# A change to a kernel

A Trainium2 kernel in raw Bass. Each change is traced through the code before it is run; then its result is given, and at the end why.

## The inputs

From the reference program:

~~~python
D_MODEL = 1024
BATCH = 1
SEQ = 1024
DEPTH = 1
CHUNK = 64
HEAD_DIM = 64
PLE_DIM = 256
EPS = 1e-6
A_HEADS = 8
A_KV_HEADS = 2
A_GROUP = A_HEADS // A_KV_HEADS
A_WINDOW = 128
A_BAND_CHUNKS = A_WINDOW // CHUNK
A_WIDTH = A_HEADS * HEAD_DIM
A_QKV = (A_HEADS + 2 * A_KV_HEADS) * HEAD_DIM
B_HEADS = 16
B_HEAD_DIM = 64
B_WIDTH = B_HEADS * B_HEAD_DIM
B_GROUPS = 2
B_STATE = 128
B_CONV = 4
B_XBC = B_WIDTH + 2 * B_GROUPS * B_STATE
B_IN = B_WIDTH + B_XBC + B_HEADS
C_HEADS = 8
C_WIDTH = C_HEADS * HEAD_DIM
C_LEFT_CHUNKS = 8
C_BAND_CHUNKS = C_LEFT_CHUNKS + 1
C_REL_FUTURE = CHUNK - 1
C_REL_PAST = 256
C_REL_SIZE = C_REL_FUTURE + C_REL_PAST + 1
C_QKV = 3 * C_WIDTH
MIX_WIDTH = A_WIDTH + B_WIDTH + C_WIDTH
IN_WIDTH = A_QKV + B_IN + C_QKV
PEER_HEADS = 8
PEER_KEYS = 128
PEER_EXPERTS = PEER_KEYS * PEER_KEYS
PEER_KEY_DIM = 256
PEER_TOPK = 16
PEER_TOKEN_BLOCK = 128
kernel_name = "hybrid_stream_swa_ssd_chunkrel_peer"
~~~

The reference program's inputs, by name, type and shape:

~~~text
x: float32 [1, 1024, 1024]
p: float32 [1, 1, 1024, 256]
mix_norm: float32 [1, 1024]
w_in: float32 [1, 1024, 4880]
a_q_norm: float32 [1, 64]
a_k_norm: float32 [1, 64]
a_sinks: float32 [1, 8]
a_out_norm: float32 [1, 512]
b_conv_w: float32 [1, 4, 1536]
b_conv_b: float32 [1, 1536]
b_dt_bias: float32 [1, 16]
b_a_log: float32 [1, 16]
b_d: float32 [1, 16]
b_out_norm: float32 [1, 1024]
c_q_norm: float32 [1, 64]
c_k_norm: float32 [1, 64]
c_rel_bias: float32 [1, 8, 320]
c_out_norm: float32 [1, 512]
w_out: float32 [1, 2048, 1024]
ffn_norm: float32 [1, 1024]
peer_w_query: float32 [1, 1024, 2048]
peer_sub_keys: float32 [1, 8, 2, 128, 128]
peer_u: float32 [1, 16384, 1024]
peer_v: float32 [1, 16384, 1024]
ple_norm: float32 [1, 1024]
ple_w_gate: float32 [1, 1024, 1024]
ple_w_proj: float32 [1, 256, 1024]
~~~

## The kernel

This version passes the check below. Parts that the changes do not touch are left out, as marked.

~~~python
from contextlib import ExitStack
import numpy as np
import concourse.bass as bass
from concourse import mybir
F32 = mybir.dt.float32
U32 = mybir.dt.uint32
ALU = mybir.AluOpType
ACT = mybir.ActivationFunctionType
AX = mybir.AxisListType
P = 128
SEQ, D = 1024, 1024
TILES = SEQ // P
DCH = D // P
CHUNK, HD = 64, 64
EPS = 1e-6
NEG = -1e30
A_HEADS, A_KV = 8, 2
A_WIDTH, A_QKV = 512, 768
A_PAIRS = A_HEADS // 2
B_WIDTH, B_HEADS, B_GROUPS, B_CONV = 1024, 16, 2, 4
B_HALF = B_WIDTH // B_GROUPS
B_XBC = 1536
XCH = B_XBC // P
# ... lines 24 to 32 left out
GT = 2
GROUPS = TILES // GT
NG = GT * P
RW, UNIT, WCH = 3, 512, 4
RU, RV, Q = 7, 9, 4
STEPS = P // Q
MORE_U, MORE_V = 4, 4
KEPT = 2
GROW_U, GROW_V = 742, 702
# ... lines 42 to 48 left out
LAST = TILES - 1
QUERY_UNITS = 4
LATER = dict(PE=0, ACT=0, DVE=0, SP=0)
# ... lines 52 to 58 stand in the diff
        self.eng, self.sem, self.n = eng, sem, 0
    def link(self, ins):
        self.n += 1
        ins.then_inc(self.sem, 1)
        self.eng.wait_ge(self.sem, self.n)
def blend(*lists):
    at = [((i + 0.5) / len(steps), n, i) for n, steps in enumerate(lists) for i in range(len(steps))]
# ... lines 66 to 68 left out
def tiles_of(g):
    return range(g * GT, g * GT + GT)
# ... lines 71 to 76 left out
    for n, (_, t) in enumerate(c_items(g, half)):
# ... lines 78 to 98 left out
def projected_steps(g):
    turn = lambda kind: [("c_turn", t, kind) for t in tiles_of(g)]
# ... lines 101 to 112 left out
    for half in range(2):
# ... lines 114 to 116 left out
        for u, parts in enumerate(units):
# ... lines 118 to 135 left out
def scan_steps(t):
    halves = lambda kind: [(kind, t, c) for c in range(B_GROUPS)]
# ... lines 138 to 147 left out
def own_o(t, *parts):
    steps = [("o1", t, c, part) for c, part in parts or o_order(t // GT)[6 if t >= GT else 2:]]
    if t >= GT:
        return steps
    return [st for step in steps for st in [step] + [("o_add", *step[1:3])] * (step[3] == 3)]
def query_steps(g, units):
    out = []
# ... lines 155 to 161 stand in the diff
            out = out[:-2] + [("n1", g + 1)] + out[-2:]
        if u == QUERY_UNITS - 1 and g + 1 < GROUPS:
            out = out[:-2] + [("n1_r", g + 1)] + out[-2:]
        out += [(st, t, u) for st in ("q_t", "q_s") for t in tiles_of(g)]
    return out
def front_steps(g):
    out = [] if g else [("n1", g), ("n1_r", g)]
    out += [("n1_t", t, half) for t in tiles_of(g) for half in range(2)]
# ... lines 170 to 176 left out
    first, second = (scan_steps(t) for t in tiles_of(g))
    gates = [("z_gate", t) for t in tiles_of(g)]
    turned = [[("y_t", "b", t, half) for half in range(2)] for t in tiles_of(g)]
    mixed = [("y_t", which, t, 0) for which in "ac" for t in tiles_of(g)]
    if g == 0:
        beside = blend([[step] for step in c[2:]], [silu + z[1:2], first[:1] + z[2:3]])
# ... lines 183 to 194 stand in the diff
def turned_norm(t):
    return [("n2_t", t, half) for half in range(2)]
def first_tile():
# ... lines 198 to 211 stand in the diff
def norm_no(t):
    return t if t < GT else GT - 1 + t // GT
PACE = dict(n1=0.2, n1_r=0.2, n1_t=1.2, p=4.7, a_k=0.7, a_turn=1.2, c_turn=1.2, a_s=0.9, a_t=1.2, a_v=0.9, c_s=1.2, c_u=1.2, c_v=0.9, x=3.7,
            dt=1.8, cs=0.4, z=4.7, zh=4.7, y_n=9.0, b_seg=1.4, b_turn=1.2, b_cb=1.0, b_off=4.0, b_diag=3.5, b_state=0.6, y_t=1.2, b_n=12.0, o=4.7, n2=4.0, o1=1.8, p1=1.8,
            n2_t=1.2, q_t=1.2, q_s=1.2)
# ... lines 217 to 247 left out
    return step[0] not in ("g_in", "g_p", "g_ple")
# ... lines 249 to 257 left out
def beside_slots():
# ... lines 259 to 263 left out
        for step in steps:
            put(n, step)
    for i, step in enumerate(late):
        put(18 + 8 * i // len(late), step)
    for g, (begin, end) in zip(range(1, GROUPS), FRONT_SPANS):
        steps = front_steps(g) + query_steps(g, range(QUERY_UNITS))
        cost = np.cumsum([PACE.get(st[0], 0.2) for st in steps])
        n, first, last = begin, slot_time(begin), slot_time(end)
        for step, c in zip(steps, cost):
# ... lines 273 to 280 left out
        for i, step in enumerate(gate_steps(t)):
            put(n + (4 if n < SEQ else 6) * i, step)
    for i, step in enumerate(step for step in gate_steps(LAST) if not needs_sum(step)):
        put(SLOTS - 24 + 4 * i, step)
    return todo
def whole_program(later):
    out, todo = before_slots(), beside_slots()
    for n in range(SLOTS):
# ... lines 289 to 295 stand in the diff
        return [n - early]
    return [n - BEHIND] if n >= BEHIND + RV else []
# ... lines 298 to 300 left out
class BankPlan:
    def __init__(self):
        self.filled, self.copied, self.banks, self.used = {}, {}, {}, {}
        self.last, self.held, self.turn = {}, {}, 0
    def take(self, key, pool, width, copies, counted=True, hold=False):
        free = [b for b in pool if b not in self.held.values()]
        places = [(b,) for b in free] if width == 1 else [(b, b + 1) for b in free if b % 2 == 0 and b + 1 in free]
        place = min(places, key=lambda banks: (max(self.used.get(b, -1) for b in banks), banks))
        name = "b" + "".join(str(b) for b in place)
        waits = sorted({self.last[b] for b in place if b in self.last})
        begin = self.copied.get(name, 0)
        self.banks[key] = Bank(name, self.filled.get(name, 0), waits, begin, begin + copies)
        self.filled[name] = self.filled.get(name, 0) + counted
        self.copied[name] = begin + copies
        self.turn += 1
        for b in place:
            self.last[b] = (name, begin + copies)
            self.used[b] = self.turn
            if hold:
                self.held[key, b] = b
# ... lines 321 to 324 left out
def plan_banks():
    plan = BankPlan()
    copies_of = dict(akv=3, aq=2, ck=2, cq=2, cv=1)
    singles = dict(n1_t=1, a_k=GT, a_turn=1, c_turn=1, a_t=1, c_u=1, x=3, z=1, dt=1, b_turn=2, b_cb=2, b_off=1, b_diag=1,
# ... lines 329 to 334 left out
    for n, step in order:
# ... lines 336 to 374 left out
        elif kind in ("a_s", "c_s"):
# ... lines 376 to 386 left out
        elif kind == "c_o":
            plan.release(("c_out", at[0], at[1]))
        elif kind in ("g_mm", "g_ple") and at[1] == 0:
# ... lines 390 to 396 stand in the diff
            at_un = sorted({plan.last[b] for b in (6, 7) if b in plan.last})
    return plan, at_acc, at_un
# ... lines 399 to 404 left out
class Trunk:
    def __init__(self, nc, ctx, io):
# ... lines 407 to 409 left out
        plan, self.acc_before, self.un_before = plan_banks()
# ... lines 411 to 416 left out
        self.ps = ctx.enter_context(nc.psum_tensor("ps", [P, 8, 512], F32))
# ... lines 418 to 421 left out
        HB = GT * B_HEADS
        self.ident = sb("ident", [P, P])
        self.tri = sb("tri", [P, P])
# ... lines 425 to 431 stand in the diff
        self.hist = sb("hist", [P, XCH, B_CONV - 1])
        self.dist = sb("dist", [P, 2 * P])
# ... lines 434 to 437 left out
        self.gain_row = sb("gain_row", [P, D])
        self.front = sb("front", [P, 26118])
# ... lines 440 to 460 left out
        self.uT = cut(6144, 2048).rearrange("p (c n) -> p c n", n=NG)
# ... lines 462 to 464 left out
        in_yT = lambda at, n: cut(8192 + at, n)
        arena = lambda at, n: cut(18432 + at, n)
        self.x_in = in_yT(2048, 2048).rearrange("p (b n) -> p b n", n=D)
        self.a_logits = in_yT(0, 1024).rearrange("p (b s n) -> p b s n", b=2, s=2)
        self.pT_a = in_yT(1024, 1024).rearrange("p (b k n) -> p b k n", b=2, n=P)
        self.a_bias = in_yT(2048, 2048).rearrange("p (h n) -> p h n", n=2 * P)
# ... lines 471 to 477 stand in the diff
        self.qT_a = arena(0, 1024).rearrange("p (a n) -> p a n", n=NG)
        self.third_logits = arena(0, C_KEYS)
        self.qT_c = arena(1024, 1024).rearrange("p (a n) -> p a n", n=NG)
# ... lines 481 to 488 left out
        self.raw = arena(7168, 518).rearrange("p (b n) -> p b n", n=NG + B_CONV - 1)
        self.junk = arena(7168, 512)
        self.y_b = arena(2048, 2048).rearrange("p (t n) -> p t n", n=B_WIDTH)
# ... lines 492 to 498 stand in the diff
        self.ext = in_yT(320, C_NEAR + P)[0:C_HEADS]
        self.neg = in_yT(1216, 512)
        self.wg = cut(0, 8192).rearrange("p (c n) -> p c n", n=D)
# ... lines 502 to 514 left out
        self.rs = sb("rs", [P, TILES])
# ... lines 516 to 527 left out
        self.halves = sb("halves", [P, 2, TOPK])
# ... lines 529 to 540 left out
        self.after = dram("after", (SEQ, D))
# ... lines 542 to 565 left out
        self.filled = {p: sem(f"filled_{p}") for p in used}
        self.copied = {p: sem(f"copied_{p}") for p in used}
# ... lines 568 to 575 left out
        (self.consts_in, self.row_in, self.tile_here, self.tile_held, self.h_out, self.scores_taken, self.consts_made, self.a_dist, self.ext_made,
         self.ext_out, self.skew_out, self.skew_cut, self.far_made, self.a_bias_full, self.sub_here, self.rows_ready,
         self.qk_ready, self.sink_turned, self.zeroed, self.steps_made, self.row_gain_in, self.act_link, self.dve_link, self.w_free, self.n1_root,
         self.n1_rs, self.xn_full, self.sq_sum, self.rooted, self.hn_full, self.a_p_full, self.se_full, self.se_exp,
# ... lines 580 to 586 stand in the diff
            "consts_in row_in tile_here tile_held h_out scores_taken consts_made a_dist ext_made "
            "ext_out skew_out skew_cut far_made a_bias_full sub_here rows_ready "
            "qk_ready sink_turned zeroed steps_made row_gain_in act_link dve_link w_free n1_root "
            "n1_rs xn_full sq_sum rooted hn_full a_p_full se_full se_exp "
# ... lines 591 to 597 stand in the diff
    def const_parts(self):
        at, parts = 0, []
        for n in CONSTS.values():
            parts.append(self.consts[:, at:at + n])
            at += n
        return parts
    def u_slot(self, n):
        if n < GROW_U:
            return self.u_ring[:, n % RU, :], self.u_in[n % RU], n // RU * 16 + 16
        turn, slot = divmod(n - GROW_U, RU + MORE_U)
# ... lines 608 to 610 left out
    def h_of(self, t):
        return self.tile_io[:, t, :] if t < GT else self.h[:, t % GT, :]
# ... lines 613 to 631 left out
    def v_slot(self, n):
        if n < GROW_V:
            return self.v_ring[:, n % RV, :], self.v_in[n % RV], n // RV * 16 + 16
        turn, slot = divmod(n - GROW_V, RV + MORE_V)
# ... lines 636 to 638 left out
def sync_program(nc, sp, k, io):
    x = io["x"][0]
    rows = lambda ap, t: ap[t * P:(t + 1) * P, :]
    pitch = C_NEAR + P
    every = k.c_bias_all.rearrange("q (h m) -> q h m", h=C_HEADS)
    def filled(key):
        b = k.bank[key]
        sp.wait_ge(k.filled[b.place], b.n + 1)
    def copied(key):
        b = k.bank[key]
        sp.wait_ge(k.copied[b.place], b.done)
# ... lines 650 to 685 left out
    def repeat_bias_rows():
        sp.wait_ge(k.ext_out, 32)
        sp.dma_start(k.skew.rearrange("h (q m) -> h q m", q=P), k.ext_rows.unsqueeze(1).broadcast_to([C_HEADS, P, pitch])).then_inc(k.skew_out, 16)
# ... lines 689 to 694 left out
    def before_out(g):
# ... lines 696 to 699 left out
        for lt in range(GT):
            sp.dma_start(k.h_of(g * GT + lt), rows(x, g * GT + lt)).then_inc(k.h_in[lt], 16)
        if g == 0:
            sp.dma_start(k.gain_row[:], io["ffn_norm"][0].partition_broadcast(P)).then_inc(k.row_gain_in, 16)
# ... lines 704 to 710 stand in the diff
                filled(("o", g, 1, lt))
            for t in tiles_of(g + 1):
# ... lines 713 to 717 left out
    def stream_in(t):
# ... lines 719 to 723 left out
        sp.dma_start(k.tile_io[:, t % 2, :], rows(k.stream, t)).then_inc(k.tile_here, 16)
    def gate_weights():
        for lt in range(GT):
# ... lines 727 to 729 left out
    def gate_tile(t):
        if t:
            filled(("g_p", t - 1))
        sp.dma_start(k.p_tok, rows(io["p"][0, 0], t)).then_inc(k.p_in, 16)
        if t < LAST - KEPT:
# ... lines 735 to 737 left out
            sp.dma_start(k.hg[:, t % 2, :], rows(k.after, t)).then_inc(k.hg_in[t % 2], 16)
# ... lines 739 to 743 left out
        for half in range(2):
# ... lines 745 to 747 left out
    for step in whole_program(LATER["SP"]):
# ... lines 749 to 800 left out
        for turn in k.block_end.get(step, ()):
# ... lines 802 to 808 left out
    fill.link(nc.gpsimd.affine_select(out=k.ident[:], in_=k.ident[:], compare_op=ALU.not_equal, fill=1.0, base=0,
                                      pattern=[[-1, P]], channel_multiplier=1))
    fill.link(nc.gpsimd.memset(k.tri[:], 1.0))
    fill.link(nc.gpsimd.affine_select(out=k.tri[:], in_=k.tri[:], compare_op=ALU.is_ge, fill=0.0, base=0,
                                      pattern=[[1, P]], channel_multiplier=-1))
# ... lines 814 to 825 left out
        for lt in range(GT):
# ... lines 827 to 838 left out
        row, here, _ = k.u_slot(n)
# ... lines 840 to 851 left out
        row, here, _ = k.v_slot(n)
# ... lines 853 to 860 left out
def scalar_program(nc, act, k):
    chain = Chain(act, k.act_link)
    act_fn = nc.scalar.activation
    def filled(key):
        b = k.bank[key]
        act.wait_ge(k.filled[b.place], b.n + 1)
        return b, k.place[b.place], k.copied[b.place]
    def copied(key):
        b = k.bank[key]
        act.wait_ge(k.copied[b.place], b.done)
    def root(mean, width):
        return act_fn(mean, mean, ACT.Sqrt, bias=k.eps[:, 0:1], scale=1.0 / width)
# ... lines 873 to 878 left out
        for lt in range(GT):
# ... lines 880 to 883 left out
    def n1_scale(g):
        for lt in range(GT):
            act.wait_ge(k.n1_rs, GT * g + lt + 1)
            act_fn(k.xn[:, lt, :], k.x_in[:, lt, :], ACT.Copy, scale=k.ms[:, lt:lt + 1]).then_inc(k.xn_full, 1)
    def a_bias(g):
# ... lines 889 to 891 left out
        for i in range(A_HEADS):
            slope = float(np.float32(2.0 ** (-8.0 * (i + 1) / A_HEADS)))
            act_fn(k.a_bias[:, i, :], k.dist[:], ACT.Copy, scale=slope).then_inc(k.a_bias_full, 1)
    def squares(g, unit, lt, src, n, copied_):
# ... lines 896 to 898 left out
        act_fn(k.sq[:, o % 2, 0:n], src, ACT.Square).then_inc(copied_, 1)
    def project(g, unit, half):
        if half == 0:
            return
        for lt, t in enumerate(tiles_of(g)):
            _, ps, copied_ = filled(("p", g, unit, lt))
            if unit == "akv":
                squares(g, unit, lt, ps[:, 0:P], P, copied_)
                act_fn(k.kn_a[:, lt, :], ps[:, 0:P], ACT.Copy).then_inc(copied_, 1)
                act_fn(k.v_a[:, t % 3, :], ps[:, P:2 * P], ACT.Copy).then_inc(copied_, 1)
            elif unit == "aq":
                squares(g, unit, lt, ps, UNIT, copied_)
                act_fn(k.qn_a[:, lt].rearrange("p a s d -> p s a d"), ps.rearrange("p (s a d) -> p s a d", s=2, d=HD),
                       ACT.Copy).then_inc(copied_, 1)
            elif unit == "cv":
                act_fn(k.v_c[:, t % 6, :], ps, ACT.Copy).then_inc(copied_, 1)
            elif unit in ("ck", "cq"):
# ... lines 916 to 926 stand in the diff
        at, n = dict(a=(0, 20), ck=(20, 16), cq=(36, 16))[kind]
        root(k.hm[:, at:at + n], HD).then_inc(k.rooted, 1)
    def gains():
        act.wait_ge(k.qk_ready, 2)
    def a_k(g):
        if g == 0:
            gains()
        _, ps, copied_ = filled(("a_k", g))
        for lt, t in enumerate(tiles_of(g)):
            act_fn(k.kT_a[:, t % 3, :], ps[:, lt * P:(lt + 1) * P], ACT.Copy, scale=k.qk_gain[:, 1:2]).then_inc(copied_, 1)
    def a_turn(t):
        _, ps, copied_ = filled(("a_turn", t))
        lt = t % GT
        act_fn(k.qT_a[:, :, lt * P:(lt + 1) * P], ps.rearrange("p (a n) -> p a n", n=P), ACT.Copy, scale=k.qk_gain[:, 0:1]).then_inc(copied_, 1)
    def c_turn(t, kind):
        _, ps, copied_ = filled(("c_turn", t, kind))
        lt = t % GT
        dst, gain = ((k.kT_c[:, :, t % 6, :], k.qk_gain[:, 3:4]) if kind == "ck" else
                     (k.qT_c[:, :, lt * P:(lt + 1) * P], k.qk_gain[:, 2:3]))
        act_fn(dst, ps.rearrange("p (a n) -> p a n", n=P), ACT.Copy, scale=gain).then_inc(copied_, 1)
    def a_s(t, p):
        o, lt = t * A_PAIRS + p, t % GT
        n = min(t + 1, 2) * P
        copied(("a_s", t, p))
        for side in range(2):
            i = p + 4 * side
            part = k.a_logits[:, o % 2, side, 0:n]
            act_fn(part, part, ACT.Exp, bias=k.a_neg[:, lt, i:i + 1], scale=-1.0, accum_out=k.a_sum[:, lt, i:i + 1]).then_inc(k.a_p_full, 1)
    def copy_turned(key, no, n):
        _, ps, copied_ = filled(key)
        act_fn((k.pT_a if key[0] == "a_t" else k.pT_c)[:, no % 2, 0:n, :], ps[:, 0:n * P].rearrange("p (k n) -> p k n", n=P), ACT.Copy).then_inc(copied_, 1)
    def a_sinks(t):
        act.wait_ge(k.se_full, t + 1)
        part = k.a_sink[:, t % GT, :]
        act_fn(part, part, ACT.Exp, scale=-1.0).then_inc(k.se_exp, 1)
    def c_s(g, half, n):
        i, t = c_items(g, half)[n]
        o, lt = (g * 2 + half) * 8 + n, t % GT
        copied(("c_s", g, half, n))
        part = k.c_logits_of(o)[:, 0:len(c_keys(t)) * P]
        act_fn(part, part, ACT.Exp, bias=k.c_neg[:, lt, i:i + 1], scale=-1.0, accum_out=k.c_sum[:, lt, i:i + 1]).then_inc(k.c_p_full, 1)
    def x_copy(g, c):
        _, ps, copied_ = filled(("x", g, c))
# ... lines 970 to 993 left out
        b, ps, copied_ = filled(("cs", g))
# ... lines 995 to 1003 left out
        _, ps, copied_ = filled(("z", t, u))
        act_fn(k.z_of(t // GT)[:, t % GT, u * UNIT:(u + 1) * UNIT], ps, ACT.Copy).then_inc(copied_, 1)
    def y_n(g):
# ... lines 1007 to 1010 left out
        parts = [y[:, lt, :] for y in (k.y_a, k.y_c) for lt in range(GT)]
        for i, part in enumerate(parts):
# ... lines 1013 to 1015 left out
        for i, part in enumerate(parts):
            act_fn(part, part, ACT.Copy, scale=k.ms[:, 2 + i:3 + i]).then_inc(k.yn_full, 1)
    def b_seg_part(t, i):
        g, lt = divmod(t, GT)
        b, ps, copied_ = filled(("b_seg", t, i))
# ... lines 1021 to 1035 left out
        lt, seg = t % GT, k.seg_of(t)
# ... lines 1037 to 1041 left out
        act_fn(seg, seg, ACT.Exp, scale=-1.0).then_inc(k.seg_exp, 1)
# ... lines 1043 to 1047 left out
    def b_turn(t, c):
        b, ps, copied_ = filled(("b_turn", t, c))
        copied(("y_t", "b", t - GT, 1))
        act.wait_ge(copied_, b.begin + 1)
        scale_heads(k.y_b[:, t % GT, c * B_HALF:(c + 1) * B_HALF], ps, k.rows[:, 2, :], c * 8).then_inc(copied_, 1)
    def b_off(t, c):
        _, ps, copied_ = filled(("b_off", t, c))
        scale_heads(k.xend[:, c * B_HALF:(c + 1) * B_HALF], ps, k.from_start, t % GT * B_HEADS + c * 8).then_inc(copied_, 1)
    def b_cb(t):
        b, ps, copied_ = filled(("b_cb", t))
        act.wait_ge(copied_, b.begin + 1)
        act_fn(k.bnat, ps[:, 0:2 * P], ACT.Copy).then_inc(copied_, 1)
    def z_silu(g):
# ... lines 1061 to 1063 left out
        act_fn(k.z_of(g), k.z_of(g), ACT.Silu).then_inc(k.z_full, 1)
    def b_n(t, n):
        act.wait_ge(k.gated, t + n)
        if t >= GT:
            act.wait_ge(k.bn_full, t)
        at = 6 + t % GT
# ... lines 1070 to 1074 left out
        for i in range(n):
            y = k.y_b[:, t % GT + i, :]
            act_fn(y, y, ACT.Copy, scale=k.ms[:, at + i:at + i + 1]).then_inc(k.bn_full, 1)
    def n2(t, n):
        g = t // GT
# ... lines 1080 to 1095 stand in the diff
    def q_s(t, u):
        _, ps, copied_ = filled(("q_s", t, u))
        if t >= 2:
            act.wait_ge(k.scores_taken, (t - 2) * PH + 2 * u + 2)
        act_fn(k.scores[:, t % 2, 2 * u:2 * u + 2, :], ps.rearrange("p (h n) -> p h n", h=2), ACT.Copy).then_inc(copied_, 1)
    def g_exp(kk):
# ... lines 1102 to 1104 left out
        act_fn(k.gexp[:], k.best[:], ACT.Exp, bias=k.negbest[:, 0:1], accum_out=k.gsum[:, 0:1]).then_inc(k.gexp_full, 1)
    def gelu(m):
        act.wait_ge(k.u_free, (m + 1) * PART)
        part = k.dots[:, m // PARTS % 2, m % PARTS * PART:(m % PARTS + 1) * PART]
        act_fn(part, part, ACT.Gelu).then_inc(k.gelu_full, 1)
    def w_turn(m):
        _, ps, copied_ = filled(("w_turn", m))
        act_fn(k.wT[:], ps[:, 0:PART], ACT.Copy).then_inc(copied_, 1)
    def rows_of_values(m):
        _, ps, copied_ = filled(("rows", m))
# ... lines 1115 to 1117 left out
        act_fn(k.idx_v[:, m % 2, :], ps[:, 0:PART], ACT.Copy).then_inc(copied_, 1)
    def copy_scaled(key, dst, gains):
        _, ps, copied_ = filled(key)
        for c in range(4):
            act_fn(dst[:, c, :], ps[:, c * P:(c + 1) * P], ACT.Copy, scale=gains[:, c:c + 1]).then_inc(copied_, 1)
# ... lines 1123 to 1128 stand in the diff
    def g_t(t, half):
        four = slice(4 * half, 4 * half + 4)
        copy_scaled(("g_t", t, half), k.fT[:, four, :], k.ple_gain[:, four])
    spread = k.spread[:, 32:].rearrange("k (b c q m) -> k b c q m", b=2, c=EDGE, q=Q)
    def spread_weights(b):
# ... lines 1134 to 1138 left out
        for s in range(Q):
            own = slice(s * PART, (s + 1) * PART)
            src = k.wT[own, :].rearrange("k (q c) -> k c q", q=Q)[:, b % 2 * EDGE:(b % 2 + 1) * EDGE, :]
            act_fn(spread[own, b % 2, :, :, s], src, ACT.Copy).then_inc(k.spread_full, 1)
    def g_root(t):
# ... lines 1144 to 1151 left out
        chain.link(act_fn(k.g_square, k.sum_of(t), ACT.Square, accum_out=k.g_ms[:, 0:1]))
        root(k.g_ms[:, 0:1], D).then_inc(k.g_root, 1)
    def g_p(t):
        _, ps, copied_ = filled(("g_p", t))
        act_fn(k.p_T, ps[:, 0:PLE].rearrange("p (c n) -> p c n", n=P), ACT.Copy).then_inc(copied_, 1)
    def g_sig(t):
        b, ps, copied_ = filled(("g_mm", t))
# ... lines 1159 to 1164 left out
        for half in range(2):
# ... lines 1166 to 1168 left out
    for step in whole_program(LATER["ACT"]):
# ... lines 1170 to 1223 left out
            z_silu(*at)
        elif kind == "b_n":
# ... lines 1226 to 1232 stand in the diff
        elif kind == "q_t":
            q_t(*at)
        elif kind == "q_s":
# ... lines 1236 to 1258 left out
def vector_program(nc, dve, k):
    chain = Chain(dve, k.dve_link)
    tt, ts, stt = nc.vector.tensor_tensor, nc.vector.tensor_scalar, nc.vector.scalar_tensor_tensor
# ... lines 1262 to 1265 left out
    def filled(key):
        b = k.bank[key]
        dve.wait_ge(k.filled[b.place], b.n + 1)
        return b, k.place[b.place], k.copied[b.place]
    def copied(key):
        b = k.bank[key]
        dve.wait_ge(k.copied[b.place], b.done)
# ... lines 1273 to 1297 left out
    def n1_t(t, half):
        if t == 0 and half == 0:
            dve.wait_ge(k.consts_in, 16)
        _, ps, copied_ = filled(("n1_t", t, half))
        lt = t % GT
# ... lines 1303 to 1305 left out
        for lt in range(GT):
# ... lines 1307 to 1311 left out
    def head_roots(g, kind):
        dve.wait_ge(k.rooted, k.root_no["root", g, kind] + 1)
        at, n = dict(a=(0, 20), ck=(20, 16), cq=(36, 16))[kind]
        chain.link(nc.vector.reciprocal(k.hm[:, at:at + n], k.hm[:, at:at + n]))
        for lt in range(GT):
            if kind == "a":
# ... lines 1318 to 1322 left out
                scale = k.hm[:, lt * 10:lt * 10 + 8].rearrange("p (s a) -> p s a", s=2).unsqueeze(3).broadcast_to([P, 2, 4, HD])
# ... lines 1324 to 1328 left out
    def a_s(t, p):
        _, ps, copied_ = filled(("a_s", t, p))
        o, (g, lt) = t * A_PAIRS + p, divmod(t, GT)
# ... lines 1332 to 1337 left out
        for side in range(2):
            i = p + 4 * side
            nc.vector.tensor_tensor_reduce(
                out=k.a_logits[:, o % 2, side, 0:n], in0=ps[:, side * 512:side * 512 + n], in1=k.a_bias[:, i, 2 * P - n:],
                scale=1.0, scalar=k.sink[:, i:i + 1], op0=ALU.add, op1=ALU.min, accum_out=k.a_neg[:, lt, i:i + 1]).then_inc(copied_, 1)
    def a_sinks(t):
        lt = t % GT
# ... lines 1345 to 1348 left out
        lt = t % GT
# ... lines 1350 to 1363 left out
        _, ps, copied_ = filled(("c_s", g, half, no))
# ... lines 1365 to 1367 left out
        o, lt, n = (g * 2 + half) * 8 + no, t % GT, len(c_keys(t)) * P
# ... lines 1369 to 1378 left out
        for lt in range(GT):
# ... lines 1380 to 1392 left out
        _, ps, copied_ = filled(("dt", g))
# ... lines 1394 to 1410 left out
        b, ps, copied_ = filled(("cs", g))
# ... lines 1412 to 1415 left out
        at = t % GT * B_HEADS + c * 8
        return spread_heads(table[:, at:at + 8], 8)
    def b_turn(t, c):
        _, ps, copied_ = filled(("b_turn", t, c))
# ... lines 1420 to 1424 left out
        _, ps, copied_ = filled(("b_cb", t))
        tt(heads(k.cbm, P), heads(ps[:, 2 * P:4 * P], P), k.tri[:].unsqueeze(1).broadcast_to([P, B_GROUPS, P]), ALU.mult).then_inc(copied_, 1)
    def b_off(t, c):
        g, o = t // GT, t * B_GROUPS + c
        b, ps, copied_ = filled(("b_off", t, c))
# ... lines 1430 to 1438 left out
        part = k.seg_of(t)[:, c * 8:c * 8 + 8, :]
        tt(part, part, k.cbm[:, c * P:(c + 1) * P].unsqueeze(1).broadcast_to([P, 8, P]), ALU.mult).then_inc(k.m_full, 1)
# ... lines 1441 to 1443 left out
        tt(y, y, k.xend[:, cols], ALU.add).then_inc(k.off_added, 1)
        dve.wait_ge(k.off_added, o + 1)
        tt(heads(k.xend[:, cols]), heads(k.xdt[:, cols]), of_heads(k.to_end, t, c), ALU.mult).then_inc(k.xend_full, 1)
    def b_diag(t, c):
        _, ps, copied_ = filled(("b_diag", t, c))
        y = k.y_b[:, t % GT, c * B_HALF:(c + 1) * B_HALF]
        tt(y, ps, y, ALU.add).then_inc(copied_, 1)
    def b_state(t, c):
        _, ps, copied_ = filled(("b_state", t, c))
        dve.wait_ge(k.state_full, t * B_GROUPS + c + 1)
        part = k.state[:, c * B_HALF:(c + 1) * B_HALF]
        tt(part, ps, part, ALU.add).then_inc(copied_, 1)
    def z_gate(t):
        dve.wait_ge(k.z_full, t // GT + 1)
# ... lines 1458 to 1460 left out
        tt(y, y, k.z_of(t // GT)[:, t % GT, :], ALU.mult).then_inc(k.gated, 1)
    def y_t(which, t, half):
        _, ps, copied_ = filled(("y_t", which, t, half))
        lt = t % GT
        at = dict(a=0, b=4 + 4 * half, c=12)[which]
        tt(k.yT[:, at:at + 4, lt * P:(lt + 1) * P], ps.rearrange("p (c n) -> p c n", n=P),
           k.out_gain[:, at:at + 4].unsqueeze(2).broadcast_to([P, 4, P]), ALU.mult).then_inc(copied_, 1)
    def o_half(g, c, lt):
        _, ps, copied_ = filled(("o", g, c, lt))
        dve.wait_ge(k.h_in[lt], 16 * (g + 1))
# ... lines 1471 to 1483 stand in the diff
        chain.link(nc.vector.match_replace(scratch, vals[:, 0:8], src, -3e38))
        chain.link(nc.vector.max(vals[:, 8:16], scratch))
        return nc.vector.max_index(idx[:, 8:16], vals[:, 8:16], scratch)
    def top(kk, step):
# ... lines 1488 to 1518 left out
        else:
# ... lines 1520 to 1527 left out
            ts(k.negbest[:], k.best[:, 0:1], -1.0, None, ALU.mult).then_inc(k.best_full, 1)
    def g_norm(kk):
        dve.wait_ge(k.gexp_full, kk + 1)
        chain.link(nc.vector.reciprocal(k.gsum[:], k.gsum[:]))
        at = kk % PH * TOPK
        ts(k.gates[:, kk // PH % 2, at:at + TOPK], k.gexp[:], k.gsum[:, 0:1], None, ALU.mult).then_inc(k.gates_full, 1)
    def keep_un(t):
        if through_hbm(t):
            dve.wait_ge(k.tile_here, t // GT * 16)
        elif t >= GT:
            dve.wait_ge(k.tile_held, t // GT)
# ... lines 1539 to 1546 stand in the diff
        row, here, count = k.u_slot(n)
        dve.wait_ge(here, count)
        if j == 0:
            dve.wait_ge(k.un_kept, t + 1)
        nc.vector.tensor_tensor_reduce(out=row, in0=row, in1=k.un_ps, scale=1.0, scalar=0.0, op0=ALU.mult, op1=ALU.add,
                                       accum_out=k.dots[:, t % 2, j:j + 1]).then_inc(k.u_free, 1)
    def weigh(m):
# ... lines 1554 to 1558 left out
        t, part = m // PARTS, slice(m % PARTS * PART, (m % PARTS + 1) * PART)
        tt(k.weights[:, part], k.dots[:, t % 2, part], k.gates[:, t % 2, part], ALU.mult).then_inc(k.weights_full, 1)
    def add_values(t):
        dve.wait_ge(k.v_free, (t + 1) * STEPS)
        dve.wait_ge(k.un_kept, t + 1)
# ... lines 1564 to 1568 left out
        if t < LAST:
            place = k.sum_of(t) if t >= LAST - KEPT else k.tile_io[:, t % 2, :]
            tt(place, k.acc_ps, k.tile_io[:, t % 2, :], ALU.add).then_inc(k.sum_full, 1)
            return
        dve.wait_ge(k.stored, 16 * LAST)
        for half in range(2):
            cols = half_of(half)
            tt(k.hg[:, LAST % 2, cols], k.acc_ps[:, cols], k.tile_io[:, LAST % 2, cols], ALU.add).then_inc(k.sum_full, 1)
    def g_t(t, half):
        _, ps, copied_ = filled(("g_t", t, half))
# ... lines 1579 to 1581 left out
        b, ps, copied_ = filled(("g_ple", t))
# ... lines 1583 to 1595 left out
    for step in whole_program(LATER["DVE"]):
# ... lines 1597 to 1650 left out
        elif kind == "y_t" and not by_scalar("y_t", at[1]):
            y_t(*at)
        elif kind == "o_add":
            t, c = at
# ... lines 1655 to 1660 stand in the diff
            g_norm(*at)
        elif kind == "un":
# ... lines 1663 to 1675 left out
def tensor_program(nc, pe, k):
    mm, turn = nc.tensor.matmul, nc.tensor.transpose
    ident = k.ident[:]
# ... lines 1679 to 1687 left out
    def copied(key):
        b = k.bank[key]
        pe.wait_ge(k.copied[b.place], b.done)
# ... lines 1691 to 1700 left out
    def n1_t(t, half):
        pe.wait_ge(k.xn_full, t + 1)
        ps, filled = open_(("n1_t", t, half))
# ... lines 1704 to 1707 left out
    def project(g, unit, half):
# ... lines 1709 to 1723 left out
        for lt, t in enumerate(tiles_of(g)):
# ... lines 1725 to 1728 left out
                last.then_inc(filled, 1)
        if half == 0:
# ... lines 1731 to 1739 stand in the diff
        for c in range(WCH):
            last = mm(ps, k.uT[:, half * WCH + c, cols(t)], w[:, c, :], start=(half == 0 and c == 0), stop=(half == 1 and c == WCH - 1))
# ... lines 1742 to 1747 left out
        ps, filled = open_(("a_k", g))
        for lt in range(GT):
# ... lines 1750 to 1754 left out
        ps, filled = open_(("a_turn", t))
# ... lines 1756 to 1760 left out
        ps, filled = open_(("c_turn", t, kind))
# ... lines 1762 to 1770 left out
        ps, filled = open_(("a_s", t, p))
# ... lines 1772 to 1797 left out
    def y_t(which, t, half):
# ... lines 1799 to 1818 left out
    def c_u(g, half, u):
        parts, items = c_units(g, half)[u], c_items(g, half)
        first = (g * 2 + half) * 8
# ... lines 1822 to 1827 left out
    def c_v(g, half, u):
        parts, items = c_units(g, half)[u], c_items(g, half)
# ... lines 1830 to 1934 left out
    def own_part(t, c, part):
# ... lines 1936 to 1941 left out
        if part == 3:
            last.then_inc(filled, 1)
# ... lines 1944 to 1954 stand in the diff
        ps, filled = open_(("q_t", t, u))
        for j in range(4):
            last = turn(ps[:, j * P:(j + 1) * P], k.q[:, t % GT, j * P:(j + 1) * P], ident)
# ... lines 1958 to 2003 left out
    def g_t(t, half):
# ... lines 2005 to 2136 left out
def weight_blocks(w_in, w_out, w_query):
    rows = WCH * P
    z0, x0, c0 = A_QKV, A_QKV + B_WIDTH, A_QKV + B_IN
    laid = lambda w: w.reshape(-1, P, w.shape[1]).transpose(1, 0, 2).reshape(P, -1)
    halves = lambda w, at: [laid(w[half * rows:(half + 1) * rows, at:at + UNIT]) for half in range(2)]
    blocks = [laid(w_in[:, A_WIDTH:A_QKV])]
# ... lines 2143 to 2151 left out
    return np.ascontiguousarray(np.stack(blocks)), laid(w_in[:, x0 + B_XBC:x0 + B_XBC + B_HEADS])
def constants(of, dt_weights):
    by_channel = lambda a: a.reshape(-1, P).T
# ... lines 2155 to 2161 stand in the diff
def kernel(**inputs):
    import concourse.bacc as bacc
# ... lines 2164 to 2166 left out
    of = lambda name: np.asarray(inputs[name])[0]
# ... lines 2168 to 2175 left out
~~~

## The check

Each version is built for the chip and then run in the instruction-level simulator with its race detector on. The run must end, and the outputs must be finite and agree with the reference within bounds. A version can fail by a data race, a semaphore race, a deadlock, NaN or inf, wrong values, a read of memory that it has not written, or a refusal by the build. The simulator fills memory that was never written with NaN and refuses most reads of bytes that still belong to an earlier tile. The race detector takes semaphore waits and drains, with what follows from them, as order. Queue order serves between TensorE's matmuls and transposes, except in the row-tile case below; on another engine it does not order a compute instruction's write after an earlier compute instruction's read, whatever the distance. It also counts as data races, when nothing orders them, two engines on one PSUM bank and 32-partition quadrant, reads included; two matmuls from different row tiles of one tiling mode into one bank and quadrant; and two Pool instructions in which different Q7 cores both read or both write the same 16 partitions, the cores being counted from each operand's start partition. A wait on an engine's compute instruction covers its earlier compute instructions. Most reads of SBUF or PSUM bytes last written under another tensor's name are refused, padding included.

## Change 1, to the kernel above

~~~diff
--- before.py
+++ after.py
@@ -52,7 +52,7 @@
 PROJECTED = ("aq", "ck", "cq", "cv")
 U_AKV, U_P, U_X, U_Z, U_O, U_Q, UNITS = 0, 1, 9, 15, 19, 27, 35
 KEPT_BLOCKS = (U_O + 4, U_O + 5, U_O + 6, U_O + 7, U_Q + 1)
-CONSTS = dict(mix_gain=DCH, out_gain=16, ple_gain=DCH, qk_gain=4, sink=A_HEADS, rows=3 * B_HEADS, taps=XCH * B_CONV, conv_bias=XCH,
+CONSTS = dict(mix_gain=DCH, ffn_gain=DCH, out_gain=16, ple_gain=DCH, qk_gain=4, sink=A_HEADS, rows=3 * B_HEADS, taps=XCH * B_CONV, conv_bias=XCH,
               dt_weights=DCH * B_HEADS)
 class Chain:
     def __init__(self, eng, sem):
@@ -155,7 +155,8 @@
     for u in units:
         if g and u == 0:
             first, second = ([("p1", t, u, half) for half in range(2)] for t in tiles_of(g))
-            out += turned_norm(g * GT) + first[:1] + [("o_add", g * GT + 1, 1), ("n2", g * GT + 1, 1)] + turned_norm(g * GT + 1) + second[:1] + [("hold", g * GT)] + first[1:] + second[1:]
+            even, odd = tiles_of(g)
+            out += first[:1] + [("n2_t", even, 1), ("n2", even, 1), ("o_add", odd, 1)] + second[:1] + [("n2_t", odd, 1), ("hold", even), ("n2", odd, 1)] + first[1:] + second[1:]
         else:
             out += project(g, f"q{u}")
         if u == QUERY_UNITS - 2 and g + 1 < GROUPS:
@@ -183,12 +184,13 @@
         out += bias + c[:2] + z[:1] + [step for steps in beside for step in steps] + [("y_n", g)] + z[3:] + mixed
         out += first[1:4] + second[:1] + first[4:6] + o[:1] + first[6:] + [("z_silu", g)] + gates[:1]
         out += second[1:4] + [("b_n", 0, 1)] + second[4:6] + o[1:2] + second[6:] + gates[1:] + [("b_n", 1, 1)]
-        out += turned[0] + own_o(0) + [("n2", 0, 1)]
+        blocks, halves = own_o(0), turned_norm(0)
+        out += turned[0] + blocks[:6] + halves[:1] + blocks[6:]
     else:
         out += silu + bias + c + [("y_n", g)] + z + first[:SEG_PARTS] + mixed + first[SEG_PARTS:] + second + [("z_silu", g)] + gates + [("b_n", g * GT, GT)]
         out += o[:2] + turned[0] + turned[1] + o[2:5] + [("o_add", t, 0) for t in tiles_of(g)] + o[5:]
         first, second = (own_o(t) for t in tiles_of(g))
-        out += first + second[:1] + [("o_add", g * GT, 1), ("n2", g * GT, 1)] + second[1:]
+        out += first + [("n2_t", t, 0) for t in tiles_of(g)] + second[:1] + [("o_add", g * GT, 1)] + second[1:]
     return out
 def query_of(t, u):
     return [("p1", t, u, half) for half in range(2)], [("q_t", t, u), ("q_s", t, u)]
@@ -198,14 +200,14 @@
     first, first_keys = query_of(0, 0)
     second, second_keys = query_of(0, 1)
     tops = [[("top", k, i) for i in range(6)] for k in range(2)]
-    out = [("y_t", "b", 1, half) for half in range(2)] + own_o(1, (1, 0)) + turned_norm(0)
-    out += first + [("un", 0)] + first_keys + tops[0] + [("g_exp", 0)] + tops[1] + [("g_norm", 0)]
+    out = first[:1] + turned_norm(0)[1:] + [("n2", 0, 1)] + [("y_t", "b", 1, half) for half in range(2)]
+    out += first[1:] + [("un", 0)] + own_o(1, (1, 0)) + first_keys + tops[0] + [("g_exp", 0)] + tops[1] + [("g_norm", 0)]
     out += own_o(1, (1, 1), (0, 2)) + second[:1] + own_o(1, (0, 3)) + second[1:]
     return out + second_keys[:1] + own_o(1, (1, 2)) + second_keys[1:] + [("g_exp", 1)]
 def second_tile():
     first, first_keys = query_of(1, 0)
     second, second_keys = query_of(1, 1)
-    return [own_o(1, (1, 3)), [("n2", 1, 1)] + turned_norm(1) + first, first_keys[:1] + second[:1] + first_keys[1:],
+    return [own_o(1, (1, 3)), turned_norm(1) + [("n2", 1, 1)] + first, first_keys[:1] + second[:1] + first_keys[1:],
             second[1:], second_keys]
 def through_hbm(t):
     return t >= GT and t % GT > 0
@@ -289,7 +291,7 @@
         out += slot_steps(n) + todo.get(n - later, [])
     return out + last_steps()
 def by_scalar(kind, t):
-    return t < LAST if kind == "g_t" else t >= GT
+    return t < LAST if kind == "g_t" else t >= (1 if kind == "n2_t" else GT)
 def v_rows(n):
     early = BEHIND - RV
     if early <= n < BEHIND:
@@ -390,7 +392,7 @@
             plan.take((kind, at[0]), pool, 2, 1, hold=(kind == "g_ple" and at[0] == LAST))
         elif kind in singles:
             t = at[1] if kind == "y_t" else at[0]
-            plan.take(step, pool, 1, 4 if kind in ("n1_t", "y_t", "g_t") and by_scalar(kind, t) else singles[kind])
+            plan.take(step, pool, 1, 4 if kind in ("n1_t", "y_t", "n2_t", "g_t") and by_scalar(kind, t) else singles[kind])
         if n < BEHIND:
             at_acc = sorted({plan.last[b] for b in (4, 5) if b in plan.last})
         if n < 0:
@@ -425,7 +427,7 @@
         self.ones = sb("ones", [P, P])
         self.eps = sb("eps", [P, 1])
         self.consts = sb("consts", [P, sum(CONSTS.values())])
-        self.mix_gain, self.out_gain, self.ple_gain, self.qk_gain, self.sink, rows, taps, self.conv_bias, wdt = self.const_parts()
+        self.mix_gain, self.ffn_gain, self.out_gain, self.ple_gain, self.qk_gain, self.sink, rows, taps, self.conv_bias, wdt = self.const_parts()
         self.rows = rows.rearrange("p (j h) -> p j h", h=B_HEADS)
         self.taps = taps.rearrange("p (c j) -> p c j", j=B_CONV)
         self.wdt = wdt.rearrange("p (c n) -> p c n", n=B_HEADS)
@@ -471,7 +473,6 @@
         self.c_logits = in_yT(0, 1280).rearrange("p (b n) -> p b n", n=C_KEYS)
         self.pT_c = in_yT(1280, 1024).rearrange("p (b k n) -> p b k n", b=2, n=P)
         self.c_bias = in_yT(2304, 1280).rearrange("p (b n) -> p b n", n=C_KEYS)
-        self.q = in_yT(0, 1024).rearrange("p (b n) -> p b n", n=UNIT)
         self.seg = in_yT(1024, 2048).rearrange("p (h l) -> p h l", l=P)
         self.xdt = cut(6144, 1024)
         self.xend = cut(7168, 1024)
@@ -492,7 +493,8 @@
         self.bnat = arena(7168, 256)
         self.cbm = arena(7424, 256)
         self.skT = arena(0, 2048).rearrange("p (h k) -> p h k", k=PK)
-        self.un = arena(2048, 2048).rearrange("p (t n) -> p t n", n=D)
+        self.q = arena(2048, 1024).rearrange("p (b n) -> p b n", n=UNIT)
+        self.squared = arena(2048, 2048).rearrange("p (t n) -> p t n", n=D)
         self.h = arena(4096, 2048).rearrange("p (t n) -> p t n", n=D)
         self.qT = arena(6144, 1024).rearrange("p (b n) -> p b n", n=UNIT)
         self.head_row = in_yT(0, REL_SIZE)[0:C_HEADS]
@@ -580,7 +582,7 @@
          self.pv_done, self.c_p_full, self.yn_root, self.yn_rs, self.yn_full, self.bn_root, self.bn_rs, self.bn_full,
          self.raw_full, self.conv_full, self.silu_full, self.dt_soft, self.dt_exp, self.dt_done, self.dtA_full, self.tables_full,
          self.cs_out, self.seg0_in, self.seg1_in, self.seg_exp, self.seg_rel, self.m_full, self.xend_full, self.off_added, self.state_full,
-         self.z_full, self.gated, self.n2_root, self.n2_rs, self.un_full, self.un_kept,
+         self.z_full, self.gated, self.n2_root, self.n2_rs, self.un_kept,
          self.idx_full, self.best_full, self.gexp_full, self.gates_full, self.u_free, self.v_free, self.gelu_full, self.weights_full,
          self.spread_full, self.sum_full, self.after_out, self.wg_in, self.p_in, self.g_root, self.g_rs, self.g_done,
          self.stored) = (sem(name) for name in (
@@ -591,7 +593,7 @@
             "pv_done c_p_full yn_root yn_rs yn_full bn_root bn_rs bn_full "
             "raw_full conv_full silu_full dt_soft dt_exp dt_done dtA_full tables_full "
             "cs_out seg0_in seg1_in seg_exp seg_rel m_full xend_full off_added state_full "
-            "z_full gated n2_root n2_rs un_full un_kept "
+            "z_full gated n2_root n2_rs un_kept "
             "idx_full best_full gexp_full gates_full u_free v_free gelu_full weights_full "
             "spread_full sum_full after_out wg_in p_in g_root g_rs g_done "
             "stored").split())
@@ -704,7 +706,8 @@
         sp.dma_start(k.skT.rearrange("p h k -> p (h k)"), io["keys_turned"]).then_inc(k.sub_here, 16)
     def keep_tiles(g):
         for t in filter(through_hbm, tiles_of(g)):
-            sp.wait_ge(k.un_full, t + 1)
+            for c in range(2):
+                copied(("o", g, c, t % GT))
             sp.dma_start(rows(k.stream, t), k.h_of(t)).then_inc(k.h_out, 16)
         if g + 1 < GROUPS:
             for lt in range(GT):
@@ -916,11 +919,14 @@
                 squares(g, unit, lt, ps, UNIT, copied_)
                 act_fn(k.cn[:, "kq".index(unit[1]), lt, :], ps, ACT.Copy).then_inc(copied_, 1)
             else:
-                act_fn(k.q[:, lt, :], ps, ACT.Copy).then_inc(copied_, 1)
+                scaled_query(t, ps, copied_)
+    def scaled_query(t, ps, copied_):
+        act.wait_ge(k.n2_rs, t + 1)
+        act_fn(k.q[:, t % GT, :], ps, ACT.Copy, scale=k.rs[:, t:t + 1]).then_inc(copied_, 1)
     def first_query(t, u, half):
         if half:
             _, ps, copied_ = filled(("p", t // GT, f"q{u}", t % GT))
-            act_fn(k.q[:, t % GT, :], ps, ACT.Copy).then_inc(copied_, 1)
+            scaled_query(t, ps, copied_)
     def head_roots(g, kind):
         last = k.sq_no[g, "aq" if kind == "a" else kind, GT - 1]
         act.wait_ge(k.sq_sum, last + 1)
@@ -1080,16 +1086,12 @@
         for lt in range(t % GT, t % GT + n):
             copied(("o", g, 1, lt))
         for i in range(t, t + n):
-            chain.link(act_fn(k.un[:, i % GT, :], k.h_of(i), ACT.Square, accum_out=k.rs[:, i:i + 1]))
+            chain.link(act_fn(k.squared[:, i % GT, :], k.h_of(i), ACT.Square, accum_out=k.rs[:, i:i + 1]))
         root(k.rs[:, t:t + n], D).then_inc(k.n2_root, 1)
     def hold(t):
         copied(("o", t // GT, 1, 0))
         act.wait_ge(k.after_out, 16 * (t - 1))
         act_fn(k.tile_io[:, t % 2, :], k.h_of(t), ACT.Copy).then_inc(k.tile_held, 1)
-    def n2_t(t, half):
-        _, ps, copied_ = filled(("n2_t", t, half))
-        lt = t % GT
-        act_fn(k.uT[:, 4 * half:4 * half + 4, lt * P:(lt + 1) * P], ps.rearrange("p (c n) -> p c n", n=P), ACT.Copy).then_inc(copied_, 1)
     def q_t(t, u):
         _, ps, copied_ = filled(("q_t", t, u))
         act_fn(k.qT[:, t % GT, :], ps, ACT.Copy).then_inc(copied_, 1)
@@ -1123,6 +1125,9 @@
     def n1_t(t, half):
         four = slice(4 * half, 4 * half + 4)
         copy_scaled(("n1_t", t, half), k.uT[:, four, t % GT * P:(t % GT + 1) * P], k.mix_gain[:, four])
+    def n2_t(t, half):
+        four = slice(4 * half, 4 * half + 4)
+        copy_scaled(("n2_t", t, half), k.uT[:, four, t % GT * P:(t % GT + 1) * P], k.ffn_gain[:, four])
     def y_t(which, t, half):
         at = dict(a=0, b=4 + 4 * half, c=12)[which]
         copy_scaled(("y_t", which, t, half), k.yT[:, at:at + 4, t % GT * P:(t % GT + 1) * P], k.out_gain[:, at:at + 4])
@@ -1226,7 +1231,7 @@
             b_n(*at)
         elif kind == "n2":
             n2(*at)
-        elif kind == "n2_t":
+        elif kind == "n2_t" and by_scalar("n2_t", at[0]):
             n2_t(*at)
         elif kind == "hold":
             hold(*at)
@@ -1471,13 +1476,12 @@
         h = k.h_of(g * GT + lt)[:, c * UNIT:(c + 1) * UNIT]
         tt(h, ps, h, ALU.add).then_inc(copied_, 1)
     def n2(t, n):
-        g = t // GT
-        if t == 0:
-            dve.wait_ge(k.row_gain_in, 16)
         inverse(k.n2_root, t + 1, k.rs[:, t:t + n], k.n2_rs)
-        dve.wait_ge(k.n2_rs, t + 1)
-        for lt in range(t % GT, t % GT + n):
-            stt(k.un[:, lt, :], k.h_of(g * GT + lt), k.rs[:, g * GT + lt:g * GT + lt + 1], k.gain_row[:], ALU.mult, ALU.mult).then_inc(k.un_full, 1)
+    def n2_t(t, half):
+        _, ps, copied_ = filled(("n2_t", t, half))
+        lt, four = t % GT, slice(4 * half, 4 * half + 4)
+        tt(k.uT[:, four, lt * P:(lt + 1) * P], ps.rearrange("p (c n) -> p c n", n=P),
+           k.ffn_gain[:, four].unsqueeze(2).broadcast_to([P, 4, P]), ALU.mult).then_inc(copied_, 1)
     def sixteen_best(vals, idx, src, scratch):
         chain.link(nc.vector.max(vals[:, 0:8], src))
         chain.link(nc.vector.max_index(idx[:, 0:8], vals[:, 0:8], src))
@@ -1539,8 +1543,10 @@
         if t:
             dve.wait_ge(k.u_free, t * KK)
         else:
+            dve.wait_ge(k.row_gain_in, 16)
             for place, count in k.un_before:
                 dve.wait_ge(k.copied[place], count)
+        dve.wait_ge(k.n2_rs, t + 1)
         stt(k.un_ps, k.tile_io[:, t % 2, :], k.rs[:, t:t + 1], k.gain_row[:], ALU.mult, ALU.mult).then_inc(k.un_kept, 1)
     def dot(n):
         t, j = divmod(n, KK)
@@ -1655,6 +1661,8 @@
             o_half(t // GT, c, t % GT)
         elif kind == "n2":
             n2(*at)
+        elif kind == "n2_t" and not by_scalar("n2_t", at[0]):
+            n2_t(*at)
         elif kind == "top":
             top(*at)
         elif kind == "g_norm":
@@ -1731,9 +1739,8 @@
             last.then_inc(k.w_free, 1)
     def first_query(t, u, half):
         w = block(t // GT, U_Q + 2 * u + half)
+        copied(("n2_t", t, half))
         if half == 0:
-            for part in range(2):
-                copied(("n2_t", t, part))
             ps, filled = open_(("p", t // GT, f"q{u}", t % GT))
         else:
             ps, filled = again(("p", t // GT, f"q{u}", t % GT))
@@ -1944,11 +1951,11 @@
         elif frees_block("o1", t, c, part):
             last.then_inc(k.w_free, 1)
     def n2_t(t, half):
-        pe.wait_ge(k.un_full, t + 1)
+        copied(("o", t // GT, half, t % GT))
         ps, filled = open_(("n2_t", t, half))
         for c in range(4):
             at = (4 * half + c) * P
-            last = turn(ps[:, c * P:(c + 1) * P], k.un[:, t % GT, at:at + P], ident)
+            last = turn(ps[:, c * P:(c + 1) * P], k.h_of(t)[:, at:at + P], ident)
         last.then_inc(filled, 1)
     def q_t(t, u):
         copied(("p", t // GT, f"q{u}", t % GT))
@@ -2155,7 +2162,7 @@
     repeated = lambda a: np.repeat(a.reshape(1, -1), P, axis=0)
     twice = lambda a: np.concatenate([a, a]).reshape(P, 1)
     taps = of("b_conv_w").reshape(B_CONV, XCH, P).transpose(2, 1, 0).reshape(P, -1)
-    parts = [by_channel(of("mix_norm"))] + [by_channel(of(name)) for name in ("a_out_norm", "b_out_norm", "c_out_norm", "ple_norm")]
+    parts = [by_channel(of("mix_norm")), by_channel(of("ffn_norm"))] + [by_channel(of(name)) for name in ("a_out_norm", "b_out_norm", "c_out_norm", "ple_norm")]
     parts += [twice(of(name)) for name in ("a_q_norm", "a_k_norm", "c_q_norm", "c_k_norm")] + [repeated(of("a_sinks"))]
     parts += [repeated(of(name)) for name in ("b_dt_bias", "b_a_log", "b_d")] + [taps, by_channel(of("b_conv_b")), dt_weights]
     return np.ascontiguousarray(np.concatenate(parts, axis=1))
~~~

### Trace

**1. The hunks in order.**
- `CONSTS` gains `ffn_gain` (8 words).
- `query_steps` and `front_steps` move `n2_t`, `n2`, `o_add`, `hold`.
- `first_tile` and `second_tile` are reordered.
- `by_scalar` gives `n2_t` to ACT from t=1; the plan counts 4 copies for it there.
- `const_parts` is unpacked with one more name.
- `q` moves from `in_yT(0,1024)` to `arena(2048,1024)`; `un` becomes `squared`.
- Semaphore `un_full` goes.
- `keep_tiles` waits on the `o` copies.
- The ACT query copies take `scale=rs`; `n2` writes `squared`; ACT `n2_t` applies the gain.
- DVE `n2` only inverts, a DVE `n2_t` appears, and `un` takes over two waits.
- PE `first_query` waits per half, and `n2_t` transposes `h`.
- The host constants gain `ffn_norm`.

**2. Constants.** Is the order the same in all places? Dict: mix 8, ffn 8, out 16, ple 8. Unpack: `mix_gain, ffn_gain, out_gain, ple_gain`. Host: mix_norm, ffn_norm, then a, b, c (4+8+4=16), ple. They agree. The tensor grows by 32 bytes per partition; the total cannot be formed from the printed lines.

**3. Arithmetic.** Before: u = h·rs·gain, then u@W. Now `uT` = hᵀ·gain by channel, and the product is scaled by `rs` per token. The token is the output partition of the query product, so `rs[:, t:t+1]` is the right shape. `four` selects chunks 0–3 or 4–7, matching `at = (4*half+c)*P`. The values agree up to rounding.

**4. Copy counts.** For t=0, DVE `tt` increments once, and the plan must give `singles["n2_t"]`; the old single ACT copy fits 1. For t≥1, `copy_scaled` increments 4 times and the plan has 4. Dispatch: ACT under `by_scalar`, DVE under `not by_scalar`. Exactly one engine copies each bank. DVE reads one PSUM tensor and one SBUF constant, which is legal.

**5. Does PE read `h` before it is complete?** `copied(("o", t//GT, half, t%GT))` precedes the transposes. `o_half` adds column half c=half, exactly the 512 columns turned. Half 0 can go before c=1 is added, because the columns are disjoint.

**6. Group 0 order.** `blocks[:6]` must contain `("o_add",0,0)`, or DVE `n2_t(0,0)` would stand in front of the add its PE partner needs. Tile 1's explicit order is (1,0),(1,1),(0,2),(0,3),(1,2),(1,3). If tile 0 shares that order, `own_o(0)` is those six with the add after (0,3), at index 4. Six entries include it. `o_order` itself is left out. `("o_add",0,1)` is at index 7, before `n2_t(0,1)` in `first_tile`.

**7. Order for g≥1.** Steps: first (even c1 complete), `n2_t(even,0)`, `n2_t(odd,0)`, a second part, `o_add(even,1)`, the rest of second; then `p1(even,0,0)`, `n2_t(even,1)`, `n2(even)`, `o_add(odd,1)`, `second[:1]`, `n2_t(odd,1)`, `hold`, `n2(odd)`. Each transpose follows its add. ACT `n2(odd)` waits for `o_add(odd,1)`, which is earlier on DVE. `scaled_query(even)` waits `n2_rs >= even+1`; DVE `n2(even)` increments it earlier in the list. No cycle arises from data alone.

**8. Cycle through PSUM banks?** With acc in banks 4, 5 and un in 6, 7, the pool beside the slots looks like 0–3. If `n2_t(even,1)` took the bank of `o(g,1,1)`, PE would wait for `o_add(odd,1)`, DVE would wait in `n2(even)` for ACT, and ACT would wait in `n2_t(even,1)` for PE: a hang. Whether `o` is taken with `hold=True` lies in the left-out lines of `plan_banks`. Four `y_t` takes (`turned`) already fall between `o[:2]` and `o[2:5]`, while `o` banks are open; least-used rotation over four banks would return to an open bank there unless they are held. The passing order thus suggests holding. Among these steps, the takes during the open time of `p(even)` were `n2_t` odd twice and `p` odd; now they are `n2_t(even,1)`, `p` odd, `n2_t(odd,1)`: three again. No failure is shown.

**9. `n2_rs` counts.** Each `n2(t,1)` raises `n2_root` and `n2_rs` once, for t=0,1,2…7 in order. For t=0: wait 1; t=3: wait 4; t=7: wait 8. `un` waits for the same on its own engine, after its own `n2(t)`. Its write of `un_ps` still waits `un_before` or `u_free`, and `row_gain_in` is now awaited at t=0.

**10. `q` over other data.** `q` lt 0 is arena 2048–2560, lt 1 is 2560–3072. `squared[0]` is 2048–3072, `squared[1]` 3072–4096, `y_b` the same two halves.
- In group 0, `n2(0)` overwrites `y_b[0]`. It waits on `o(0,1,0)`, whose matmuls used `yT` made from the `y_b[0]` transposes, so these are complete. `y_b[1]`, still to be turned, lies at 3072 and is untouched by `q`.
- `n2(1)` writes 3072–4096 after `o(0,1,1)`, so after `y_t b 1`. It misses `q`.
- `q` write after the `squared` write: `chain.link` waits for the square.
- Unit u+1 over unit u: ACT has waited `filled(q_t)` for the same tile, so PE's reads are done. At the next group `b_turn` follows the same waits.
- Why the move matters: tile 1's (1,0) part now reads `yT` after tile 0's query is copied. The old place, `in_yT(0)`, overlapped `yT` chunks 0–3; the new one does not.

**11. Unseen arena names.** `n1_r(g+1)` stands before the q3 steps, and `n1_scale` writes `xn`, whose place is in left-out lines. If `xn` were in arena 2048–3072, q3's `q` would overwrite it before `n1_t(g+1)`. The printed lines do not show it.

**12. `uT` over `xdt` and `xend`.** `uT` is cut 6144–8192, `xdt` and `xend` its halves. `n2_t(0,0)` now writes in `front_steps(0)`. Tile 1's scan ends with `second[6:]`, before its gate; PE's reads precede the transpose in completion order, since the Trainium skill says matmuls complete in program order. DVE's reads of `xend` fed `y_b` before the gate and norm. ACT's later writes follow through the same chain.

**13. `h` reuse and the store.** `keep_tiles` waits both column halves of `o`, all that `h` needs. The new PE reads of `h` end before `filled(n2_t)`, which ACT awaits; later group writes follow that. `n2`'s read is linked. For tiles 0 and 1, `tile_io` is only read here.

**14. Weight ring.** `p1(0,0,0)` now precedes tile 1's (1,0), so U_O+2, U_O+3 and U_Q+0 must be present together. `RW` is 3, and U_O+4…7 and U_Q+1 are in `KEPT_BLOCKS`, so three fit if kept blocks sit elsewhere. The last users keep their order: tile 1 (1,0), (1,1), then tile 1's query. The loading code is left out.

**15. Weighing.** No certain fault appears. The residual risks are a hang from bank rotation or the weight ring, and an unseen name under the new `q`. The riskiest new access is PE's transpose of `h`, closed by `copied(("o", t // GT, half, t % GT))`; next is `q` at arena 2048, closed by the waits in `n2` and `q_t`. The forecast is that it passes.

Verdict before the run: it passes the check (chance of passing: 75 in 100).

### Result

The version passed the check. It also gave the right result on a Trainium2 chip.

## Why change 1 passed

A near version failed with a data race:

~~~text
RaceCondition: Single-core race (core 0)
WRITE(front) without proper synchronization with prior op READ(front) which is PE instruction #566, but this WRITE is only synchronized with PE instructions through #565.
Prior Instruction I-20425 :  PE Matmult wait:S[copied_b0]>=18 out=[dt.float32@ps_set:[[4096, 128], [1, 512]]] in=[dt.float32@front_set:[[26118, 128], [1, 512]], dt.float32@front_set+8320:[[26118, 128], [1, 128]]] start_tensor_calc=True stop_tensor_calc=False tile_size=(128, 128) tile_position=(0, 0) 
[cut]
~~~

From that version to this one:

~~~diff
--- before.py
+++ after.py
@@ -474,5 +474,4 @@
         self.pT_c = in_yT(1280, 1024).rearrange("p (b k n) -> p b k n", b=2, n=P)
         self.c_bias = in_yT(2304, 1280).rearrange("p (b n) -> p b n", n=C_KEYS)
-        self.q = in_yT(0, 1024).rearrange("p (b n) -> p b n", n=UNIT)
         self.seg = in_yT(1024, 2048).rearrange("p (h l) -> p h l", l=P)
         self.xdt = cut(6144, 1024)
@@ -495,5 +494,6 @@
         self.cbm = arena(7424, 256)
         self.skT = arena(0, 2048).rearrange("p (h k) -> p h k", k=PK)
-        self.un = arena(2048, 2048).rearrange("p (t n) -> p t n", n=D)
+        self.q = arena(2048, 1024).rearrange("p (b n) -> p b n", n=UNIT)
+        self.squared = arena(2048, 2048).rearrange("p (t n) -> p t n", n=D)
         self.h = arena(4096, 2048).rearrange("p (t n) -> p t n", n=D)
         self.qT = arena(6144, 1024).rearrange("p (b n) -> p b n", n=UNIT)
@@ -1087,5 +1087,5 @@
             copied(("o", g, 1, lt))
         for i in range(t, t + n):
-            chain.link(act_fn(k.un[:, i % GT, :], k.h_of(i), ACT.Square, accum_out=k.rs[:, i:i + 1]))
+            chain.link(act_fn(k.squared[:, i % GT, :], k.h_of(i), ACT.Square, accum_out=k.rs[:, i:i + 1]))
         root(k.rs[:, t:t + n], D).then_inc(k.n2_root, 1)
     def hold(t):
~~~

The risky spot is `first_tile`. It now issues tile 0's query blocks (`first[1:]`) before `own_o(1, (1, 0))`. PE therefore reads `yT` chunks 0 to 3 for tile 1 after the matmuls that ACT awaits in `first_query`. ACT then writes `q` after `filled(("p", ...))`, and nothing makes it wait for that later read.

In the near version `q` was `in_yT(0, 1024)`, words 8192 to 9216, which is exactly `yT` chunks 0 to 3. The message shows PE #566 with a stationary operand at front+8320. That is 8192+128, chunk 0 of tile 1, with start True. The write is ordered only through #565. The writer is not named; it is likely ACT's `scaled_query` for tile 0 (words 8192 to 8704), with #565 the last query matmul.

The kernel before the change had the same overlap. There `own_o(1, (1, 0))` stood before the query, so the wait on the query's fill covered that read.

This version has `self.q = arena(2048, 1024)`, off `yT`. Those words were `y_b[0]`, already turned, then `squared[0]`, whose write `chain.link` completes before `q`. Renaming `un` to `squared` keeps the address.

The deciding rule comes from the message and the stated check: a wait on an engine's compute instruction covers its earlier compute instructions, not later ones, so here the later read stays unordered with the write. The chip run was right; the near version on a chip is not run.

The trace in hindsight. The forecast was right. Step 10 decided it: it found the old overlap with `yT` chunks 0–3 and the new place's protection. One statement there is false: "now reads `yT` after tile 0's query is copied". PE issues `own_o(1, (1, 0))` after the query matmuls but before `q_t`, which holds the wait on the copy; the read and the copy are unordered, and that is the race. Steps 6, 8, 11 and 14 rested in part on left-out lines: `o_order`, the holding of `o` banks, the place of `xn`, and the weight loading. The pass settles, for this build in the simulator, that neither the feared hang from banks or ring nor a clash under `q` occurs.

To carry over. When a step is moved later on one engine's queue, check whether another engine's write into the bytes it reads was ordered only because that read came before the instruction awaited; if so, the written buffer must lie elsewhere or the write must be ordered after the read again, for example by a wait.
